# A change to a kernel

A Trainium2 kernel in Tile. Each change is traced through the code before it is run; then its result is given, and at the end why.

## The inputs

From the reference program:

~~~python
D_MODEL = 1024
BATCH = 1
SEQ = 256
DEPTH = 2
HEAD_DIM = 64
A_HEADS = 8
B_HEADS = 4
C_HEADS = 4
A_WIDTH = A_HEADS * HEAD_DIM
B_WIDTH = B_HEADS * HEAD_DIM
C_WIDTH = C_HEADS * HEAD_DIM
MIX_WIDTH = A_WIDTH + B_WIDTH + C_WIDTH
MOBA_BLOCK = 256
MOBA_TOPK = 3
MOBA_QCHUNK = 128
RET_CHUNK = 256
MLSTM_CHUNK = 128
PAD_MULT = 256
CONV_K = 4
RMS_EPS = 1e-6
HEAD_NORM_EPS = 1e-5
ROPE_BASE = 10000.0
SPLIT_SIZES = [A_WIDTH] * 4 + [B_WIDTH] * 4 + [C_WIDTH] * 5 + [C_HEADS, C_HEADS]
N_IN = sum(SPLIT_SIZES)
CTX_LEN = 256
GRID_W = 64
NA_HEADS = 6
NA_WIN_H = 8
NA_WIN_W = 16
NA_QBLK_W = 16
NA_KBLK_W = NA_QBLK_W + NA_WIN_W
SW_HEADS = 6
SW_KV_HEADS = 2
SW_WINDOW = 128
SW_BLOCK = 128
CONV_DIM = 256
CONV_WIDTH = 31
D_FF = 2816
EPS = 1e-6
NEG_INF = -1e30
N_BRANCH = 3
N_MOD = 9
A_DIM = NA_HEADS * HEAD_DIM
B_Q_DIM = SW_HEADS * HEAD_DIM
B_KV_DIM = SW_KV_HEADS * HEAD_DIM
IN_DIM = 3 * A_DIM + B_Q_DIM + 2 * B_KV_DIM + 2 * CONV_DIM + N_BRANCH * D_MODEL
def setup_inputs(seed=0):
    out = dict(first_inputs(seed))
    for name, value in second_inputs(seed + 1).items():
        if name != "x":
            out[name + "_2"] = value
    return out
def setup_inputs(seed=0):
    import zlib
    import numpy as np
    out = dict(_drawn_inputs(seed))
    spreads = {}
    factors = {'conv_b': 4.732,
     'ret_norm_w': 5.351,
     'mlstm_norm_w': 6.667,
     'b_gate_2': 8.0,
     'na_rpb_2': 8.0,
     'sw_sink_2': 8.0,
     'conv_dw_b_2': 6.837,
     'conv_ln_g_2': 3.577,
     'conv_ln_b_2': 8.0}
    for name, (base, spread) in spreads.items():
        noise = np.random.default_rng([zlib.crc32(name.encode()), seed]).standard_normal(out[name].shape)
        drawn = base * np.exp(spread * noise) if base else spread * noise
        out[name] = __import__('jax').numpy.asarray(drawn.astype(out[name].dtype))
    for name, factor in factors.items():
        out[name] = (out[name] * factor).astype(out[name].dtype)
    return out
~~~

## The kernel

This version passes the check below. Parts that the changes do not touch are left out, as marked.

~~~python
from contextlib import ExitStack
import numpy as np
import concourse.bass as bass
import concourse.tile as tile
from concourse import mybir
from concourse._compat import with_exitstack
F32 = mybir.dt.float32
F32R = mybir.dt.float32r
AF = mybir.ActivationFunctionType
OP = mybir.AluOpType
AX = mybir.AxisListType
PSUM = bass.MemoryType.PSUM
# ... lines 13 to 17 left out
PIECE = 1024
# ... lines 19 to 77 left out
def build_order():
    order = []
# ... lines 80 to 107 left out
ADA_FIRST = ({n: (i,) for i, n in enumerate(("bq", "cocg", "bk", "aq1", "ag", "wo0a", "wo1a", "wo0b", "wo1b"))},
             {n: (9 + i,) for i, n in enumerate(("bq", "cocg", "bk", "ak0", "aq0", "ak1", "aq1"))})
# ... lines 110 to 115 left out
def build_chunks(order):
    chunks, cur, n = [], [], 0
    for _, pieces in order:
# ... lines 119 to 127 left out
COLS = [("norm_w", 16), ("final_norm_w", 8), ("ret_norm_w", 4), ("mlstm_norm_w", 4), ("conv_b", 8),
        ("conv_w", 32), ("norm_g_2", 48), ("final_g_2", 8), ("b_gate_2", 48), ("conv_dw_b_2", 4),
        ("conv_ln_g_2", 4), ("conv_ln_b_2", 4), ("conv_dw_w_2", 124), ("b_ada_2", 144), ("gate_bias", 4),
        ("sw_sink_2", 12)]
COL_AT = {}
# ... lines 133 to 137 left out
def _tables():
# ... lines 139 to 164 left out
    row, col = (t // 64).astype(f), (t % 64).astype(f)
    a = np.concatenate([row[:, None] * inv, col[:, None] * inv], -1).astype(f)
# ... lines 167 to 174 left out
def tile_hybrid_then_dit(ctx: ExitStack, tc: tile.TileContext, wst, xT, ctxT, c_d, cols_d, base_d, first_d, heads_d,
                         mix_d, rpb_d, out, dbg=None):
    nc = tc.nc
    PE, ACT, DVE, POOL, SP = nc.tensor, nc.scalar, nc.vector, nc.gpsimd, nc.sync
    order = build_order()
    chunks = build_chunks(order)
    consts = ctx.enter_context(tc.tile_pool(name="consts", bufs=1))
    wraw = ctx.enter_context(tc.tile_pool(name="wraw", bufs=RAW_BUFS))
    wsp = ctx.enter_context(tc.tile_pool(name="wsp", bufs=4))
    psd = ctx.enter_context(tc.tile_pool(name="psd", bufs=4, space=PSUM))
    pss = ctx.enter_context(tc.tile_pool(name="pss", bufs=2, space=PSUM))
    pst = ctx.enter_context(tc.tile_pool(name="pst", bufs=1, space=PSUM))
    pso = ctx.enter_context(tc.tile_pool(name="pso", bufs=1, space=PSUM))
    dps = lambda: psd.tile([128, 512], F32, name="psd")
    sps = lambda: pss.tile([128, 512], F32, name="pss")
    tps = lambda: pst.tile([128, 512], F32, name="pst")
    ops = lambda: pso.tile([128, 512], F32, name="pso")
    class Weights:
        def __init__(self):
            self.where, self.pieces = [], []
            off = 0
            for c, ps in enumerate(chunks):
                n = sum(piece_floats(s) for s in ps)
                at = 0
                for s in ps:
                    self.pieces.append((c, at, s))
                    at += piece_floats(s)
                self.where.append((off, n))
                off += 128 * n
            self.raw, self.parts = {}, {}
            self.loaded = self.split = self.at = 0
            self.late = None
            self.keys = [k for k, ps in order for _ in ps]
# ... lines 208 to 214 left out
        def ahead(self, upto):
            while self.split < min(upto, len(self.pieces)):
                i = self.split
                c, at, s = self.pieces[i]
                while self.loaded <= c:
                    self.load()
                f = piece_floats(s)
                r = self.raw[c]
                if s[0] in "at":
                    self.parts[i] = r
                else:
                    pool, nm = (self.late, "late") if (self.keys[i][0][0], self.keys[i][1][:3]) in LATE else (wsp, "w")
                    hi = pool.tile([128, PIECE], F32R, name=nm + "hi")
                    lo = pool.tile([128, PIECE], F32R, name=nm + "lo")
                    ACT.activation(hi[:, :f], r[:, at:at + f], AF.Copy)
                    DVE.tensor_tensor(lo[:, :f], r[:, at:at + f], hi[:, :f].bitcast(F32), op=OP.subtract)
                    k = len(s[3])
                    self.parts[i] = tuple(x[:, :f].rearrange("p (k c) -> p k c", k=k) for x in (hi, lo))
                self.split += 1
                if i + 1 == len(self.pieces) or self.pieces[i + 1][0] != c:
                    while self.loaded < min(c + RAW_BUFS, len(chunks)):
                        self.load()
        def get(self, key):
            assert self.keys[self.at] == key, (self.keys[self.at], key)
            is_ada = key[0] == "ada"
            self.ahead(self.at + (2 if is_ada else 3))
            self.at += 1
            return self.parts.pop(self.at - 1)
        def count(self, key):
            n = 0
            while self.at + n < len(self.keys) and self.keys[self.at + n] == key:
                n += 1
            return n
    W = Weights()
    class Side:
# ... lines 250 to 253 left out
        def after(self, n, fn):
            self.soon.append([n, fn])
# ... lines 256 to 268 left out
        def hook(self):
# ... lines 270 to 274 left out
            if self.slow is not None:
# ... lines 276 to 278 left out
                self.step()
        def drain(self):
            self.flush()
            while self.step():
                pass
            for _ in self.slow or ():
                pass
            self.slow = None
    side = Side()
# ... lines 288 to 293 stand in the diff
        n = parts[0][0].shape[2] // 128
        return [[tuple(x[:, kk, 128 * d:128 * d + 128] for x in pt) for pt in parts for kk in range(pt[0].shape[1])]
                for d in range(n)]
    def products(outs, ps, rhs, n0, n1):
        rh, rl = rhs
        n = len(outs[0])
        for k in range(n):
            for o, p in zip(outs, ps):
                hi, lo = o[k]
                PE.matmul(p[:, n0:n1], hi, rh[:, k, n0:n1], start=k == 0, stop=False)
                PE.matmul(p[:, n0:n1], hi, rl[:, k, n0:n1], start=False, stop=False)
                PE.matmul(p[:, n0:n1], lo, rh[:, k, n0:n1], start=False, stop=k == n - 1)
            side.hook()
    def dense(key, rhs, n0, n1, kmap=None, ps=None, first=True, last=True):
        rh, rl = [x if isinstance(x, list) else [x[:, i] for i in range(x.shape[1])] for x in rhs]
        k, total = 0, sum(len(p[2][3]) for p in W.pieces[W.at:W.at + W.count(key)])
        for _ in range(W.count(key)):
            hi, lo = W.get(key)
            if ps is None:
                ps = [dps() for _ in range(hi.shape[2] // 128)]
            for kk in range(hi.shape[1]):
                kr = kmap[k] if kmap else k
                for d, p in enumerate(ps):
                    c = slice(d * 128, d * 128 + 128)
                    o = p[:, n0:n1]
                    PE.matmul(o, hi[:, kk, c], rh[kr][:, n0:n1], start=first and k == 0, stop=False)
                    PE.matmul(o, hi[:, kk, c], rl[kr][:, n0:n1], start=False, stop=False)
                    PE.matmul(o, lo[:, kk, c], rh[kr][:, n0:n1], start=False,
                              stop=last and k == total - 1)
                side.hook()
                k += 1
        return ps
    def dense_halves(keys, rhs, halves):
        outs = [blocks(parts_of(k)) for k in keys]
        ps = [[dps() for _ in range(2)] for _ in keys]
        if len(halves) == 1:
            products(sum(outs, []), sum(ps, []), rhs, 0, 256)
        else:
            for s in halves:
                for o, p in zip(outs, ps):
                    products(o, p, rhs, 256 * s, 256 * s + 256)
        return ps
    def dense_tok(key, lhs, toks):
        lh, ll = lhs
        np_ = W.count(key)
        ps = [dps() for _ in toks]
        k = 0
        for _ in range(np_):
            hi, lo = W.get(key)
            for kk in range(hi.shape[1]):
                for p, t in zip(ps, toks):
                    c, p = slice(t, t + 128), p[:, :hi.shape[2]]
                    PE.matmul(p, lh[:, k, c], hi[:, kk], start=k == 0, stop=False)
                    PE.matmul(p, ll[:, k, c], hi[:, kk], start=False, stop=False)
                    PE.matmul(p, lh[:, k, c], lo[:, kk], start=False, stop=k == 7)
                side.hook()
                k += 1
        return ps
# ... lines 352 to 355 left out
    for i in range(4):
        SP.dma_start(XT[:, 2 * i:2 * i + 2, :256], xT[:, 2 * i:2 * i + 2])
        W.load()
    SP.dma_start(base, base_d)
    W.load()
    SP.dma_start(cols[:, 16:], cols_d[:, 16:])
    ident = base[:, 0]
    hh = consts.tile([128, 8, 512], F32R)
    hl = consts.tile([128, 8, 512], F32R)
    ones_d = consts.tile([128, 128], F32)
    ones_c = consts.tile([128, 128], F32)
    DVE.memset(ones_d, 1.0 / D)
    DVE.memset(ones_c, 1.0 / 256)
    eps6 = consts.tile([128, 1], F32)
    eps5 = consts.tile([128, 1], F32)
    one1 = consts.tile([128, 1], F32)
    DVE.memset(eps6, 1e-6)
# ... lines 373 to 375 left out
    ACT.activation(junk, one1, AF.Sqrt)
    ss = consts.tile([128, 512], F32)
    rstd = consts.tile([128, 512], F32)
    tmp_pool = ctx.enter_context(tc.tile_pool(name="tmp", bufs=2))
    tmp = lambda: tmp_pool.tile([128, 512], F32, name="tmp")
    def col(name, i, n=1):
        return cols[:, COL_AT[name] + i:COL_AT[name] + i + n]
    half = lambda h: slice(256 * h, 256 * h + 256)
    def sq_last(k, h):
        t = tmp()[:, :256]
        ACT.activation(t, XT[:, k, half(h)], AF.Square)
        return t
    def sqrt_soon():
        ACT.activation(junk, XT[:, 7, 0:1], AF.Sqrt, bias=one1, scale=0.0)
    def sq_add(k, h):
        c = half(h)
        x = XT[:, k, c]
        if k == 0:
            ACT.activation(ss[:, c], x, AF.Square)
        else:
            t = tmp()
# ... lines 397 to 409 stand in the diff
            PE.transpose(p[:, 128 * i:128 * i + 128], rc[:, i:i + 1].to_broadcast([128, 128]), ident)
    def make_rstd(h, extra=(), keep=True):
        rc = tmp_pool.tile([128, 2], F32, name="rc")
        factors(h, rc, extra)
        p = ops()
        spread(p, rc)
        if keep:
            ACT.activation(rstd[:, half(h)], p[:, :256], AF.Copy)
        return p[:, :256]
# ... lines 419 to 426 left out
    def ada_due(rows, prod):
        v = lambda x: x.rearrange("p (k t) -> p k t", k=4)
        while W.at < len(W.keys) and W.keys[W.at][0] == "ada":
            b = W.keys[W.at][1]
            r = W.get(("ada", b))
            for s in range(2):
                DVE.tensor_tensor_reduce(v(prod()), v(r), rows[s], 1.0, col("b_ada_2", b), op0=OP.mult, op1=OP.add,
                                         accum_out=mods.rearrange("p l c s -> p (l c) s")[:, b, s:s + 1])
    def mod_scale(l, i):
        DVE.scalar_tensor_tensor(gsc[:, l, i], mods[:, l, 24 * i + 8:24 * i + 16], 1.0,
                                 col("norm_g_2", 24 * l + 8 * i, 8)[:, :, None].to_broadcast([128, 8, 2]),
# ... lines 438 to 440 left out
        DVE.tensor_scalar(v, v, 0.5, None, op0=OP.mult)
    def norm_mod(l, i, h, r=None, g=None):
        c = half(h)
        for k in range(8):
            t = tmp()[:, :256]
            sh = mods[:, l, 24 * i + k, h:h + 1]
            gk = gsc[:, l, i, k, h:h + 1] if g is None else g[:, k:k + 1]
            DVE.scalar_tensor_tensor(t, XT[:, k, c], gk, rstd[:, c] if r is None else r,
                                     op0=OP.mult, op1=OP.mult)
            ACT.activation(hh[:, k, c], t, AF.Identity, bias=sh)
            DVE.scalar_tensor_tensor(hl[:, k, c], t, sh, hh[:, k, c].bitcast(F32), op0=OP.add, op1=OP.subtract)
    def residual(l, m, d, p, h):
        c = half(h)
        DVE.scalar_tensor_tensor(XT[:, d, c], p[:, c], mods[:, l, 8 * m + d, h:h + 1], XT[:, d, c],
                                 op0=OP.mult, op1=OP.add)
# ... lines 456 to 461 stand in the diff
            extra = []
            for i, o in enumerate(outs):
                ps = [dps() for _ in range(2)]
                for e in ([[0], [1]] if i == len(outs) - 1 else [[0, 1]]):
                    products([o[j] for j in e], [ps[j] for j in e], rhs, 256 * h, 256 * h + 256)
                for j, p in enumerate(ps):
                    residual(l, m, 2 * i + j, p, h)
                for d in (2 * i, 2 * i + 1):
                    if d >= end - 1 and len(halves) == 1:
                        extra.append(sq_last(d, h))
                    else:
                        sq_add(d, h)
# ... lines 474 to 480 stand in the diff
            fc = es.enter_context(tc.tile_pool(name="fc", bufs=1))
            fw = es.enter_context(tc.tile_pool(name="fw", bufs=2))
            T = fc.tile([128, first_d.shape[1]], F32)
            cos, sin, cmask = T[:, 0:256], T[:, 256:512], T[:, 512:768]
            def table(i, after=None):
                t = fw.tile([128, 384], F32, name="table", bufs=3)
                if after is not None:
                    POOL.tensor_copy(t[:, 0:1], after)
                POOL.dma_start(t, heads_d[i])
# ... lines 490 to 508 left out
            y_parts = ([[x[:, i, 256:] for i in range(8)] for x in (hh, hl)],
# ... lines 510 to 512 left out
            for x in (akp, bkp, ckp):
                POOL.memset(x, 0.0)
# ... lines 515 to 519 left out
            R = (hh, hl)
# ... lines 521 to 525 left out
            ss2 = ss[:, 256:]
            def put_padded(dst, j, p):
                for s in range(2):
                    r = slice(64 * s, 64 * s + 64)
                    DVE.tensor_tensor(dst[r, 2 * j + s, :], p[r, :256], rs[r], op=OP.mult)
            def turned(l, x, blks, w):
                yh, yl = y_parts[l]
                p = tps()
                for i, b in enumerate(blks):
                    for c in range(2):
                        PE.transpose(p[:, 256 * i + 128 * c:256 * i + 128 * c + 128],
                                     x[:, c, 128 * i:128 * i + 128], ident)
                for i, b in enumerate(blks):
                    q = p[:, 256 * i:256 * i + 256]
                    if w is None:
                        split(yh[b], yl[b], q)
                    else:
                        wc = w[:, i:i + 1]
                        ACT.activation(yh[b], q, AF.Copy, scale=wc)
                        DVE.scalar_tensor_tensor(yl[b], q, wc, yh[b].bitcast(F32),
                                                 op0=OP.mult, op1=OP.subtract)
            def head_norm(l, y, f2, f, gate, blks, w):
# ... lines 548 to 555 left out
                yield
                sq = tmp()
                ACT.activation(sq, y.rearrange("p c f -> p (c f)"), AF.Square)
                DVE.tensor_reduce(var, sq.rearrange("p (h e) -> p h e", h=8), axis=AX.X, op=OP.add)
                if f2 is not None:
                    DVE.tensor_tensor(c4(var), c4(var), tok(f2), op=OP.mult)
                ACT.activation(var, var, AF.Sqrt, bias=eps5, scale=1.0 / 64)
                DVE.reciprocal(var, var)
                DVE.tensor_tensor(c4(var), c4(var), tok(f), op=OP.mult)
                yield
# ... lines 566 to 568 left out
                yield
            def mlstm_rows(l, pre):
                t = ops()
                for i in range(2):
                    for c in range(2):
                        PE.transpose(t[0:4, 256 * i + 128 * c:256 * i + 128 * c + 128], pre[:, c, 4 * i:4 * i + 4], ident)
                fb, ib = col("gate_bias", 2 * l), col("gate_bias", 2 * l + 1)
# ... lines 576 to 581 left out
                ACT.activation(nz, nz, AF.Ln, bias=one1[0:4])
                DVE.scalar_tensor_tensor(lf, z, 0.0, nz, op0=OP.min, op1=OP.subtract)
                DVE.tensor_tensor_scan(B, one1[0:4].to_broadcast([4, 256]), lf, 0.0, op0=OP.mult, op1=OP.add)
                DVE.tensor_tensor(a, i_, B, op=OP.subtract)
                DVE.tensor_tensor_scan(nmm, a, a, 0.0, op0=OP.max, op1=OP.max)
                DVE.scalar_tensor_tensor(nm, nmm, -1.0, B, op0=OP.mult, op1=OP.subtract)
                DVE.tensor_scalar(nmm, nmm, -1.0, None, op0=OP.mult)
                def turn():
                    t = ops()
                    for kb in range(2):
                        for i, x in enumerate((a, nmm, nm)):
                            PE.transpose(t[:, 12 * kb + 4 * i:12 * kb + 4 * i + 4], x[:, 128 * kb:128 * kb + 128],
# ... lines 594 to 598 left out
                side.after(13, turn)
            def conv_silu(l, j, p):
                DVE.tensor_tensor(cpad[:, j, 3:], p[:, :256], rs, op=OP.mult)
                c = t256()
                w = lambda i: col("conv_w", 16 * l + 4 * i + j)
                DVE.tensor_scalar(c, cpad[:, j, 0:256], w(0), col("conv_b", 4 * l + j), op0=OP.mult, op1=OP.add)
# ... lines 605 to 607 left out
                ACT.activation(s, c, AF.Tanh, scale=0.5)
                if j < 2:
                    DVE.scalar_tensor_tensor(cqs[:, j], s, 1.0, c, op0=OP.add, op1=OP.mult)
                else:
                    for e in range(2):
                        r = slice(64 * e, 64 * e + 64)
                        DVE.scalar_tensor_tensor(ckp[r, 2 * (j - 2) + e], s[r], 1.0, c[r], op0=OP.add, op1=OP.mult)
            def st_scores(kp, q):
                p = sps()
                PE.matmul(p[:, :256], kp[:, :128], q, start=True, stop=True)
                PE.matmul(p[:, 256:384], kp[:, 128:], q[:, 128:], start=True, stop=True)
                return p
            def pv(o, n, v, scs):
                for s in range(2):
                    for c in range(2):
                        at = (2 * c + s) * n
                        for kb in range(c + 1):
                            q = 128 * c if kb == 0 else 256
                            PE.matmul(o[:, at:at + n], scs[s][:, q:q + 128], v(kb, s), start=kb == 0, stop=kb == c)
                return o[:, :4 * n].rearrange("p (c s e) -> p c s e", c=2, s=2)
            def mlstm(l):
                side.flush()
                for b in range(2):
                    scs = []
                    for s in range(2):
                        h = 2 * b + s
                        pw = ops()
                        for c in range(2):
                            PE.transpose(pw[:, 128 * c:128 * c + 128],
# ... lines 637 to 640 left out
                        ACT.activation(w[:, :256], w[:, :256], AF.Exp, bias=mcol[:, 0, 0, h:h + 1])
                        ACT.activation(w[:, 256:], w[:, 256:], AF.Exp, bias=mcol[:, 1, 0, h:h + 1])
# ... lines 643 to 645 left out
                        yield
                    o = ops()
                    o4 = pv(o, 65, lambda kb, s: cv[:, kb, 2 * b + s], scs)
                    dn = small("dn")[:, :4].rearrange("p (c s) -> p c s", c=2)
                    ACT.activation(dn, o4[:, :, :, 64], AF.Abs, scale=2.0)
# ... lines 651 to 654 left out
                    yield
            def retention(l):
                side.flush()
                for b in range(2):
                    scs = []
                    for s in range(2):
# ... lines 661 to 663 left out
                        for kb, c in enumerate((slice(0, 256), slice(256, 384))):
# ... lines 665 to 667 left out
                        yield
                    o = ops()
                    o4 = pv(o, 64, lambda kb, s: bv[:, kb, 128 * b + 64 * s:128 * b + 64 * s + 64], scs)
                    ACT.activation(yb[:, :, 128 * b:128 * b + 128].rearrange("p c (s e) -> p c s e", s=2), o4, AF.Copy)
                    yield
# ... lines 673 to 757 left out
            extra = (ss[:, 256:],)
# ... lines 759 to 765 left out
            for l in range(2):
# ... lines 767 to 772 left out
                side.after(2, lambda pre=pre: mlstm_rows(l, pre))
                def conv_heads(n, j):
                    for i, p in enumerate(dense((F, n), R, 0, 256)):
                        conv_silu(l, j + i, p)
                def rope_heads(n, dst):
                    for j, p in enumerate(dense((F, n), R, 0, 256)):
# ... lines 779 to 782 left out
                for c, p in enumerate(dense_tok((F, "av"), R, (0, 128))):
                    ACT.activation(av[:, c], p, AF.Copy, scale=rcol[:, c:c + 1])
# ... lines 785 to 787 left out
                for c, p in enumerate(dense_tok((F, "bcv"), R, (0, 128))):
                    ACT.activation(bv[:, c], p[:, :256], AF.Copy, scale=rcol[:, c:c + 1])
                    ACT.activation(cv[:, c, :, :64], p[:, 256:].rearrange("p (h e) -> p h e", h=4), AF.Copy,
                                   scale=rcol[:, c:c + 1])
                side.every = 1.5
                side.add(mlstm(l))
                rope_heads("bq", bqr)
                due()
                for c, p in enumerate(dense_tok((F, "cocg"), R, (0, 128))):
                    ACT.activation(gC[:, c], p, AF.Tanh, scale=hrc[:, c:c + 1])
# ... lines 798 to 801 left out
                side.add(retention(l), heads_c(l))
                for i in range(2):
                    for j, p in enumerate(dense((F, f"ak{i}"), R, 0, 256)):
                        put_padded(akp, 2 * i + j, p)
                    due()
                    for j, p in enumerate(dense((F, f"aq{i}"), R, 0, 256)):
                        DVE.scalar_tensor_tensor(aq[:, 2 * i + j], p[:, :256], 0.125, rs, op0=OP.mult, op1=OP.mult)
                    due()
                    side.add(pipeline(moba_items((2 * i, 2 * i + 1)), 4))
                    if i == 0:
                        side.add(heads_b(l))
# ... lines 813 to 815 left out
                for c, p in enumerate(dense_tok((F, "ag"), R, (0, 128))):
                    gate(gA[:, c], p, c)
                due()
                def gated():
# ... lines 820 to 824 left out
                    for b in range(4):
                        cs = slice(128 * b, 128 * b + 128)
                        DVE.tensor_tensor(ya[:, :, cs], ya[:, :, cs], gA[:, :, cs], op=OP.mult)
                        turned(l, ya[:, :, cs], (b,), None)
                        yield
                side.add(gated())
                for g in range(2):
# ... lines 832 to 836 left out
                    if g == 0:
                        side.drain()
# ... lines 839 to 842 left out
                        sums = (ops(), tps()) if l else None
                    for i, ps in zip(pair, out_ps):
                        dense((F, f"wo{i}b"), y_parts[l], 0, 256, kmap=Y_ORDER[4:], ps=ps, first=False)
                        due()
                        for j, p in enumerate(ps):
# ... lines 848 to 850 left out
                            if l == 0:
                                if d < 7:
                                    sq_add(d, 0)
                                else:
                                    extra = (sq_last(d, 0),)
                            else:
                                sq = t256()
                                ACT.activation(sq, x, AF.Square)
                                for c in range(2):
                                    PE.matmul(sums[c][:, :2], sq[:, 128 * c:128 * c + 128], sqw[:, d],
# ... lines 861 to 868 left out
            for i in range(2):
                ACT.activation(r1[:, i:i + 1], sums[i][:, 0:1], AF.Sqrt, bias=eps6)
# ... lines 871 to 874 left out
            ACT.activation(r2, r2, AF.Sqrt, bias=eps6)
            DVE.reciprocal(r2, r2)
            DVE.tensor_tensor(r2, r2, r1, op=OP.mult)
            p = ops()
# ... lines 879 to 883 left out
            for k in range(8):
                x = XT[:, k, :256]
                DVE.scalar_tensor_tensor(x, x, col("final_norm_w", k), p[:, 256:], op0=OP.mult, op1=OP.mult)
    def pipeline(items, stages):
        for t in range(len(items) + stages - 1):
            for s in reversed(range(stages)):
                i = t - s
                if 0 <= i < len(items) and items[i][s] is not None:
                    items[i][s]()
            yield
    def debug(name, ap):
        if dbg is not None and name in dbg:
            SP.dma_start(dbg[name], ap)
    def ffn(l, w, both, then, final=None):
        i = 0 if w == 1 else 2
        n = 512 if both else 256
        halves = (0, 1) if both else (0,)
        F = ("ffn", l, w)
        with ExitStack() as es:
            fp = es.enter_context(tc.tile_pool(name="ffn", bufs=1))
            ft = es.enter_context(tc.tile_pool(name="ffnt", bufs=2))
            W.late = es.enter_context(tc.tile_pool(name="late", bufs=4))
# ... lines 906 to 911 left out
            def act(j, ps):
                pa, pb = ps
                s = ft.tile([128, 512], F32, name="silu")
                ACT.activation(s[:, :n], pa[:, :n], AF.Silu)
                DVE.tensor_tensor(s[:, :n], pb[:, :n], s[:, :n], op=OP.mult)
                split(ah[:, j % 11, :n], al[:, j % 11, :n], s[:, :n])
            for j in range(22):
                if j < 2:
                    if j == 0:
                        order = (1, 0) if (l, w) == (0, 1) else halves
                        first = dense_halves([(F, "gu0"), (F, "gu1")], (hh, hl), order)
                    act(j, first[j])
                else:
                    act(j, dense((F, f"gu{j}"), (hh, hl), 0, n))
# ... lines 926 to 928 left out
                if j == 21:
                    side.flush()
                if j == 10:
                    mod_half(l, i)
                    for q in range(4):
                        for e, p in enumerate(dense((F, f"dn0{q}"), (ah, al), 0, n)):
                            for h in halves:
                                residual(l, 3 * i + 2, 2 * q + e, p, h)
            for q in range(4):
                for e, p in enumerate(dense((F, f"dn1{q}"), (ah, al), 0, n)):
                    for h in halves:
                        residual(l, 3 * i + 2, 2 * q + e, p, h)
            last_part([(F, f"dn2{q}") for q in range(4)], (ah[:, 7:], al[:, 7:]), halves, l, 3 * i + 2, then, final)
    def mix(l, both, then, between=None):
        n = 512 if both else 256
        F = ("mix", l)
        R = (hh, hl)
        es = ExitStack()
        with es:
            yp = es.enter_context(tc.tile_pool(name="mixy", bufs=1))
            y32 = yp.tile([128, 8, 512], F32)
            gab = yp.tile([128, 14, 512], F32)
            ea = ExitStack()
            with ea:
                ap = ea.enter_context(tc.tile_pool(name="mixa", bufs=1))
                aw = ea.enter_context(tc.tile_pool(name="mixw", bufs=2))
                tab = ap.tile([128, 1024], F32)
                POOL.dma_start(tab, mix_d)
                cos, sin = tab[:, :256], tab[:, 256:512]
                wmask = [tab[:, 512:768], tab[:, 768:1024]]
                qa, qb = y32[:, 0:3], y32[:, 3:6]
                kh = ap.tile([128, 4, 512], F32R)
                kl = ap.tile([128, 4, 512], F32R)
                qpad = ap.tile([128, 2, 2, 2, 128], F32R)
                V = ap.tile([128, 4, 512], F32)
# ... lines 964 to 972 stand in the diff
                    return x[:, :n].rearrange("p (s t) -> p s t", s=hv)
                def conv():
                    for j in range(2):
                        acc = parts(y32[:, 6 + j])
                        w = lambda t: col("conv_dw_w_2", 62 * l + 2 * t + j)
                        DVE.tensor_scalar(acc, upad[:, j, :hv, 0:256], w(0), col("conv_dw_b_2", 2 * l + j),
                                          op0=OP.mult, op1=OP.add)
                        for t in range(1, 31):
                            DVE.scalar_tensor_tensor(acc, upad[:, j, :hv, t:t + 256], w(t), acc,
                                                     op0=OP.mult, op1=OP.add)
                            yield
                    p = ops()
                    for j in range(2):
                        PE.matmul(p[:, :n], ones_c, y32[:, 6 + j, :n], start=j == 0, stop=j == 1)
                    for j in range(2):
                        DVE.tensor_tensor(y32[:, 6 + j, :n], y32[:, 6 + j, :n], p[:, :n], op=OP.subtract)
                    yield
                    sq = [tmp(), tmp()]
                    for j in range(2):
                        ACT.activation(sq[j][:, :n], y32[:, 6 + j, :n], AF.Square)
                    p = ops()
                    for c in range(n // 128):
                        for j in range(2):
                            PE.matmul(p[:, c:c + 1], sq[j][:, 128 * c:128 * c + 128], ones_c[:, 0:1],
                                      start=j == 0, stop=j == 1)
                    rc = aw.tile([128, 4], F32, name="m4", bufs=4)[:, :n // 128]
                    ACT.activation(rc, p[:, :n // 128], AF.Sqrt, bias=eps6)
                    DVE.reciprocal(rc, rc)
                    yield
                    r = ops()
                    spread(r, rc)
                    for j in range(2):
                        yj = y32[:, 6 + j, :n]
# ... lines 1006 to 1011 stand in the diff
                    c0 = 256 if which else 0
                    ks, ke = (256, 512) if which else (0, 512)
                    nk = ke - ks
                    for pr in range(3):
                        for qc in range(2):
                            sts = [{}, {}]
                            for s in range(2):
                                h, st = head(pr, s), sts[s]
                                def s1(h=h, st=st, pr=pr, qc=qc, s=s):
                                    p = sps()
                                    q0 = c0 + 128 * qc
                                    r = slice(64 * s, 64 * s + 64)
                                    t = turns[s] = 1 - turns[s]
                                    qh, ql = qpad[:, s, t, 0], qpad[:, s, t, 1]
                                    qf = q[r, pr, q0:q0 + 128]
                                    POOL.tensor_copy(qh[r], qf)
                                    POOL.tensor_tensor(ql[r], qf, qh[r].bitcast(F32), op=OP.subtract)
                                    k_h, k_l = kh[:, kidx(pr), ks:ke], kl[:, kidx(pr), ks:ke]
                                    PE.matmul(p[:, :nk], qh, k_h, start=True, stop=False)
                                    PE.matmul(p[:, :nk], ql, k_h, start=False, stop=False)
                                    PE.matmul(p[:, :nk], qh, k_l, start=False, stop=True)
# ... lines 1033 to 1037 left out
                                    else:
                                        b = bias(h, qc)
                                        DVE.tensor_reduce(m[:, 1:2], p[:, 256:], axis=AX.X, op=OP.max)
                                        if sink:
                                            DVE.tensor_tensor(m[:, 1:2], m[:, 1:2], col("sw_sink_2", 6 * l + h),
# ... lines 1043 to 1047 left out
                                def s2(h=h, st=st):
                                    p, m = st["p"], st["m"]
                                    P = aw.tile([128, 512], F32, name="P")
                                    ACT.activation(P[:, :nk], p[:, :nk], AF.Exp, bias=m[:, 0:1],
                                                   accum_out=m[:, 1:2])
                                    if sink:
                                        ACT.activation(m[:, 2:3], col("sw_sink_2", 6 * l + h), AF.Exp,
                                                       bias=m[:, 0:1])
# ... lines 1056 to 1059 left out
                                def s3(st=st):
                                    p = tps()
                                    for i in range(nk // 128):
                                        PE.transpose(p[:, 128 * i:128 * i + 128],
                                                     st["P"][:, 128 * i:128 * i + 128], ident)
                                    PT = aw.tile([128, 512], F32, name="PT")
                                    ACT.activation(PT[:, :nk], p[:, :nk], AF.Copy)
                                    st["PT"] = PT
                                def s4(pr=pr, qc=qc, sts=sts):
                                    o = ops()
                                    nb = nk // 128
                                    for i in range(nb):
                                        for e in range(2):
                                            vc = vcol(head(pr, e))
                                            PE.matmul(o[64 * e:64 * e + 64, :128], V[:, ks // 128 + i, vc:vc + 64],
                                                      sts[e]["PT"][:, 128 * i:128 * i + 128],
                                                      start=i == 0, stop=i == nb - 1)
                                    q0 = c0 + 128 * qc
                                    ACT.activation(y32[:, blk0 + pr, q0:q0 + 128], o[:, :128], AF.Copy)
                                items.append((s1, s2, s3, s4 if s else None))
                    return items
                def rpb_bias(h, qc):
                    b = aw.tile([128, 256], F32, name="rpb", bufs=2)
                    i = (l * 6 + h) * 2 + qc
                    POOL.dma_start(b, rpb_d[i])
# ... lines 1085 to 1092 stand in the diff
                    for g in range(4):
                        r, q = (slice(32 * x, 32 * x + 32) for x in (g, g ^ 1))
                        DVE.scalar_tensor_tensor(t[r, 256:], p[q, :256], scale, sin[r], op0=OP.mult, op1=OP.mult)
                    DVE.tensor_tensor(dst, t[:, :256], t[:, 256:], op=OP.add)
                def put_q(dst, j, p, roped):
                    n0 = 256 if roped else 0
                    if n > n0:
                        ACT.activation(dst[:, j, n0:n], p[:, n0:n], AF.Copy, scale=0.125)
                    if roped:
                        rope(p, dst[:, j, :256], 0.125)
                def values():
                    for i, p in enumerate(dense_tok((F, "v"), R, (0, 128, 256, 384))):
                        ACT.activation(V[:, i], p, AF.Copy)
                def keys():
                    p0, p1 = dense((F, "k0"), R, 0, 512)
                    split(kh[:, 0], kl[:, 0], p0)
                    split(kh[:, 1], kl[:, 1], p1)
                    p0, p1 = dense((F, "k1"), R, 0, 512)
                    split(kh[:, 2], kl[:, 2], p0)
                    split(kh[:, 3, 256:], kl[:, 3, 256:], p1[:, 256:])
                    kt = aw.tile([128, 256], F32, name="kt", bufs=1)
                    rope(p1, kt, 1.0)
                    split(kh[:, 3, :256], kl[:, 3, :256], kt)
                def queries(i):
                    p0, p1 = dense((F, f"q{i}"), R, 0, n)
                    (d0, j0), (d1, j1) = (((qa, 0), (qa, 1)), ((qa, 2), (qb, 0)), ((qb, 1), (qb, 2)))[i]
                    put_q(d0, j0, p0, d0 is qb)
                    put_q(d1, j1, p1, d1 is qb)
                if both:
                    for j, (pa, pg) in enumerate(dense_halves([(F, "u0"), (F, "u1")], R, (0, 1))):
                        keep_u(j, pa, pg)
                    side.every = 1
                    side.slow = conv()
                    values()
                    keys()
                    queries(0)
                    queries(1)
                else:
# ... lines 1131 to 1140 stand in the diff
                if both:
                    its += heads(qa, lambda pr, s: 2 * pr + s, lambda pr: pr, lambda h: 64 * h, 0, None, False, 1)
                    queries(2)
                wm = lambda h, qc: wmask[qc]
                hx = lambda pr, s: pr + 3 * s
                kx = lambda pr: 3
                vx = lambda h: 384 + 64 * (h // 3)
                its += heads(qb, hx, kx, vx, 3, wm, True, 0)
                if both:
                    its += heads(qb, hx, kx, vx, 3, None, True, 1)
                side.add(pipeline(its, 4))
                side.every = 1
                for b in range(2):
# ... lines 1154 to 1160 stand in the diff
            with ExitStack() as em:
                mp = em.enter_context(tc.tile_pool(name="mixm", bufs=1))
# ... lines 1163 to 1174 stand in the diff
                    if i == 3:
# ... lines 1176 to 1203 stand in the diff
                for i in range(4):
                    for j, p in enumerate(dense((F, f"wo0{i}"), R, 0, n)):
                        for h in halves:
# ... lines 1207 to 1212 stand in the diff
            if h == 0:
                mod_scale(l, i)
            late = (l, i, h) == (1, 1, 1)
            r = make_rstd(h, extra, keep=late)
            if not late:
                norm_mod(l, i, h, r)
        return then
    for l in range(2):
        both = l == 0
# ... lines 1222 to 1228 left out
    with tc.tile_pool(name="final", bufs=2) as rp:
        turned = []
        def final(d):
            if d == 0:
                turned.extend([sps(), sps(), tps(), ops()])
            xg = rp.tile([128, 256], F32, name="xg")
            ACT.activation(xg, XT[:, d, :256], AF.Copy, scale=col("final_g_2", d))
            for c in range(2):
                PE.transpose(turned[2 * (d // 4) + c][:, 128 * (d % 4):128 * (d % 4) + 128],
                             xg[:, 128 * c:128 * c + 128], ident)
        def store(h, extra):
            rc = tmp_pool.tile([128, 2], F32, name="rc")
            factors(0, rc, extra, p=dps())
            for f in range(2):
                for c in range(2):
                    b = 4 * c + 2 * f
                    r, p = XT[:, b:b + 2, 256:], turned[2 * f + c].rearrange("p (b t) -> p b t", b=2)
                    if c:
                        DVE.tensor_scalar(r, p, rc[:, c:c + 1], None, op0=OP.mult)
                    else:
                        ACT.activation(r, p, AF.Copy, scale=rc[:, c:c + 1])
                    (SP if c else ACT).dma_start(
                        out[128 * c:128 * c + 128, 512 * f:512 * f + 512].rearrange("p (b t) -> p b t", b=2), r)
        ffn(1, 2, False, store, final)
def pack_weights(inputs):
    chunks = build_chunks(build_order())
    total = sum(128 * sum(piece_floats(s) for s in ps) for ps in chunks)
# ... lines 1256 to 1262 left out
    for ps in chunks:
        n = sum(piece_floats(s) for s in ps)
        c = buf[off:off + 128 * n].reshape(128, n)
        at = 0
        for kind, name, layer, rows, cols in ps:
            a = src(name)
            if kind == "t":
                c[:, at:at + D] = a[layer, :, rows[0]:rows[0] + 128].T
                at += D
                continue
            for r in rows:
                starts = r if isinstance(r, tuple) else (r,)
                m128 = 128 // len(starts)
                for c0, m in cols:
                    for j, r0 in enumerate(starts if c0 >= 0 else ()):
                        c[m128 * j:m128 * j + m128, at:at + m] = a[layer, r0:r0 + m128, c0:c0 + m]
                    at += m
        off += 128 * n
    return buf
def pack_cols(inputs):
    out = np.zeros((128, NCOLS), np.float32)
    for name, n in COLS:
        a = np.asarray(inputs[name])
        at = COL_AT[name]
        if name == "gate_bias":
            for l in range(2):
                out[0:4, at + 2 * l] = a[l, 4:8]
                out[0:4, at + 2 * l + 1] = a[l, 0:4]
        elif name == "sw_sink_2":
            out[:, at:at + n] = a.reshape(1, n)
        else:
            out[:, at:at + n] = a.reshape(n, 128).T
# ... lines 1295 to 1331 left out
~~~

## The check

Each version is built for the chip and then run in the instruction-level simulator with its race detector on. The run must end, and the outputs must be finite and agree with the reference within bounds. A version can fail by a data race, a semaphore race, a deadlock, NaN or inf, wrong values, a read of memory that it has not written, or a refusal by the build. The simulator fills memory that was never written with NaN and refuses most reads of bytes that still belong to an earlier tile. Tile gives a tile its slot at its first write; tiles of one tag take their slots in the order in which the code first writes them, while other ready work may be reordered; a deadlock over slots is found when the kernel is built. The race detector takes semaphore waits and drains, with what follows from them, as order. Queue order serves between TensorE's matmuls and transposes, except in the row-tile case below; on another engine it does not order a compute instruction's write after an earlier compute instruction's read, whatever the distance. It also counts as data races, when nothing orders them, two engines on one PSUM bank and 32-partition quadrant, reads included; two matmuls from different row tiles of one tiling mode into one bank and quadrant; and two Pool instructions in which different Q7 cores both read or both write the same 16 partitions, the cores being counted from each operand's start partition. A wait on an engine's compute instruction covers its earlier compute instructions. Most reads of SBUF or PSUM bytes last written under another tensor's name are refused, padding included.

## Change 1, to the kernel above

~~~diff
--- before.py
+++ after.py
@@ -288,6 +288,9 @@
     def split(hi, lo, x, engine=ACT):
         ACT.activation(hi, x, AF.Copy)
         DVE.tensor_tensor(lo, x, hi.bitcast(F32), op=OP.subtract)
+    def half_split(hi, lo, x):
+        ACT.activation(hi, x, AF.Copy, scale=0.5)
+        DVE.scalar_tensor_tensor(lo, x, 0.5, hi.bitcast(F32), op0=OP.mult, op1=OP.subtract)
     def parts_of(key):
         return [W.get(key) for _ in range(W.count(key))]
     def blocks(parts):
@@ -397,13 +400,17 @@
             ACT.activation(t[:, :256], x, AF.Square)
             DVE.tensor_tensor(ss[:, c], ss[:, c], t[:, :256], op=OP.add)
     def factors(h, rc, extra=(), p=None):
-        p = ops() if p is None else p
-        for i in range(2):
-            c = slice(128 * i, 128 * i + 128)
-            parts = [ss[:, half(h)], *extra]
-            for j, x in enumerate(parts):
-                PE.matmul(p[:, i:i + 1], x[:, c], ones_d[:, 0:1], start=j == 0, stop=j == len(parts) - 1)
-        ACT.activation(rc, p[:, :2], AF.Sqrt, bias=eps6)
+        parts = [ss[:, half(h)], *extra]
+        ps = (ops() if p is None else p, tps()) if extra else (ops() if p is None else p,) * 2
+        at = lambda i: ps[i][:, 0:1] if extra else ps[0][:, i:i + 1]
+        for j, x in enumerate(parts):
+            for i in range(2):
+                PE.matmul(at(i), x[:, 128 * i:128 * i + 128], ones_d[:, 0:1], start=j == 0, stop=j == len(parts) - 1)
+        if extra:
+            for i in range(2):
+                ACT.activation(rc[:, i:i + 1], at(i), AF.Sqrt, bias=eps6)
+        else:
+            ACT.activation(rc, ps[0][:, :2], AF.Sqrt, bias=eps6)
         DVE.reciprocal(rc, rc)
     def spread(p, rc):
         for i in range(rc.shape[1]):
@@ -456,6 +463,8 @@
     def last_part(keys, rhs, halves, l, m, then, final=None):
         outs = [blocks(parts_of(k)) for k in keys]
         end = 2 * len(outs) - 1
+        if len(halves) == 1:
+            W.ahead(W.at + 4)
         sqrt_soon()
         final = final or (lambda d: None)
         for h in halves:
@@ -474,7 +483,10 @@
                     final(d)
             if h == 0:
                 W.ahead(W.at + 4)
-            then(h, extra)
+            if len(halves) == 1:
+                then(h, extra)
+            else:
+                side.after(7 if h else 3, lambda h=h, extra=extra: then(h, extra))
     def first_block():
         es = ExitStack()
         with es:
@@ -964,9 +976,9 @@
                 upad = ap.tile([128, 2, 2, 286], F32)
                 nsink = ap.tile([128, 6], F32)
                 DVE.tensor_scalar(nsink, col("sw_sink_2", 6 * l, 6), -1.0, None, op0=OP.mult)
-                DVE.memset(qpad.bitcast(F32), 0.0)
-                DVE.memset(upad[:, :, :, 0:15], 0.0)
-                DVE.memset(upad[:, :, :, 271:286], 0.0)
+                POOL.memset(qpad.bitcast(F32), 0.0)
+                POOL.memset(upad[:, :, :, 0:15], 0.0)
+                POOL.memset(upad[:, :, :, 271:286], 0.0)
                 hv = 2 if both else 1
                 turns = [0, 0]
                 def parts(x):
@@ -1006,6 +1018,11 @@
                         DVE.scalar_tensor_tensor(yj, yj, col("conv_ln_g_2", 2 * l + j), r[:, :n],
                                                  op0=OP.mult, op1=OP.mult)
                         DVE.tensor_scalar(yj, yj, col("conv_ln_b_2", 2 * l + j), None, op0=OP.add)
+                    yield
+                    for j in range(2):
+                        yj = y32[:, 6 + j, :n]
+                        ACT.activation(sq[j][:, :n], yj, AF.Tanh, scale=0.5)
+                        DVE.scalar_tensor_tensor(yj, sq[j][:, :n], 1.0, yj, op0=OP.add, op1=OP.mult)
                     yield
                 def heads(q, head, kidx, vcol, blk0, bias, sink, which):
                     items = []
@@ -1085,8 +1102,8 @@
                     return b
                 def keep_u(j, pa, pg):
                     s = tmp()
-                    ACT.activation(s[:, :n], pg[:, :n], AF.Sigmoid)
-                    DVE.tensor_tensor(upad[:, j, :hv, 15:271], parts(pa), parts(s), op=OP.mult)
+                    ACT.activation(s[:, :n], pg[:, :n], AF.Tanh, scale=0.5)
+                    DVE.scalar_tensor_tensor(upad[:, j, :hv, 15:271], parts(s), 1.0, parts(pa), op0=OP.add, op1=OP.mult)
                 def rope(p, dst, scale):
                     t = tmp()
                     DVE.scalar_tensor_tensor(t[:, :256], p[:, :256], scale, cos, op0=OP.mult, op1=OP.mult)
@@ -1131,10 +1148,10 @@
                     for j in range(2):
                         keep_u(j, *dense((F, f"u{j}"), R, 0, n))
                     between()
+                    for i in range(3):
+                        queries(i)
                     side.every = 1
                     side.slow = conv()
-                    for i in range(3):
-                        queries(i)
                     values()
                     keys()
                 its = heads(qa, lambda pr, s: 2 * pr + s, lambda pr: pr, lambda h: 64 * h, 0, rpb_bias, False, 0)
@@ -1154,7 +1171,7 @@
                     for i in range(4 - b):
                         for j, p in enumerate(dense((F, f"g{b}{i}"), R, 0, n)):
                             d = 2 * i + j
-                            ACT.activation(gab[:, 8 * b + d, :n], p[:, :n], AF.Identity,
+                            ACT.activation(gab[:, 8 * b + d, :n], p[:, :n], AF.Tanh, scale=0.5,
                                            bias=col("b_gate_2", 24 * l + 8 * b + d))
                 side.drain()
                 debug(f"mixy{l}", y32)
@@ -1163,12 +1180,8 @@
                 mt = em.enter_context(tc.tile_pool(name="mixt", bufs=3))
                 yh = mp.tile([128, 8, 512], F32R)
                 yl = mp.tile([128, 8, 512], F32R)
-                for j in (6, 7):
-                    s = tmp()
-                    ACT.activation(s[:, :n], y32[:, j, :n], AF.Sigmoid)
-                    DVE.tensor_tensor(y32[:, j, :n], y32[:, j, :n], s[:, :n], op=OP.mult)
                 for j in (6, 7, 0, 1, 2, 3, 4, 5):
-                    split(yh[:, j, :n], yl[:, j, :n], y32[:, j, :n])
+                    (half_split if j > 5 else split)(yh[:, j, :n], yl[:, j, :n], y32[:, j, :n])
                 ms = lambda: mt.tile([128, 512], F32, name="ms", bufs=6)
                 for i in range(4):
                     gates = [gab[:, 8 * b + 2 * i:8 * b + 2 * i + 2, :n] for b in range(2 if i < 3 else 1)]
@@ -1176,28 +1189,26 @@
                         last = mp.tile([128, 2, 512], F32)
                         gates.append(last[:, :, :n])
                         for j, p in enumerate(dense((F, "g13"), R, 0, n)):
-                            ACT.activation(gates[1][:, j], p[:, :n], AF.Identity,
+                            ACT.activation(gates[1][:, j], p[:, :n], AF.Tanh, scale=0.5,
                                            bias=col("b_gate_2", 24 * l + 14 + j))
                     gcs = []
                     for j, p in enumerate(dense((F, f"g2{i}"), R, 0, n)):
                         d = 2 * i + j
                         g = ms()
-                        ACT.activation(g[:, :n], p[:, :n], AF.Sigmoid, bias=col("b_gate_2", 24 * l + 16 + d))
+                        ACT.activation(g[:, :n], p[:, :n], AF.Tanh, scale=0.5, bias=col("b_gate_2", 24 * l + 16 + d))
                         gcs.append(g)
-                    for gs in gates:
-                        ACT.activation(gs, gs, AF.Sigmoid)
                     for j, p in enumerate(dense((F, f"oc{i}"), (yh[:, 6:8], yl[:, 6:8]), 0, n)):
-                        DVE.tensor_tensor(gcs[j][:, :n], p[:, :n], gcs[j][:, :n], op=OP.mult)
+                        DVE.scalar_tensor_tensor(gcs[j][:, :n], gcs[j][:, :n], 1.0, p[:, :n], op0=OP.add, op1=OP.mult)
                     for b, nm in enumerate(("oa", "ob")):
                         rr = (yh[:, 3 * b:3 * b + 3], yl[:, 3 * b:3 * b + 3])
                         for j, p in enumerate(dense((F, f"{nm}{i}"), rr, 0, n)):
                             t = ms()
-                            DVE.tensor_tensor(t[:, :n], p[:, :n], gates[b][:, j], op=OP.mult)
+                            DVE.scalar_tensor_tensor(t[:, :n], gates[b][:, j], 1.0, p[:, :n], op0=OP.add, op1=OP.mult)
                             dst = gab[:, 2 * i + j, :n] if b else gcs[j][:, :n]
                             DVE.tensor_tensor(dst, gcs[j][:, :n], t[:, :n], op=OP.add)
                     if i == 3:
                         for d in range(8):
-                            split(hh[:, d, :n], hl[:, d, :n], gab[:, d, :n])
+                            half_split(hh[:, d, :n], hl[:, d, :n], gab[:, d, :n])
             with ExitStack() as ew:
                 W.late = ew.enter_context(tc.tile_pool(name="late", bufs=4))
                 halves = (0, 1) if both else (0,)
@@ -1207,6 +1218,8 @@
                             residual(l, 5, 2 * i + j, p, h)
                 last_part([(F, f"wo1{i}") for i in range(4)], (hh[:, 4:], hl[:, 4:]), halves, l, 5, then)
     first_block()
+    for x in (col("b_gate_2", 0, 48), col("conv_dw_w_2", 0, 124)):
+        DVE.tensor_scalar(x, x, 0.5, None, op0=OP.mult)
     debug("first", XT[:, :, :256])
     def next_norm(l, i):
         def then(h, extra):
~~~

### Trace

1. Inventory of the diff.
- `half_split` is new: ACT writes `hi = 0.5*x`, DVE writes `lo = 0.5*x - hi`.
- `factors`: when `extra` is non-empty, its two columns go to two PSUM tiles, `p` (or `ops()`) and a new `tps()`. The loops are swapped, and there are two Sqrt instructions in that case.
- `last_part`: an extra `W.ahead(W.at + 4)` for one half. With two halves, `then` is deferred by `side.after(7 if h else 3, ...)`.
- The `qpad` and `upad` memsets move from DVE to POOL.
- `conv` gains a Tanh stage that reuses `sq`. `keep_u`, the gates and the final splits go from Sigmoid to Tanh with factors of two.
- In the one-half mix, `queries` moves ahead of `conv`.
- `b_gate_2` (48 columns) and `conv_dw_w_2` (124 columns) are halved in place after `first_block`.

2. Is the tanh algebra right? sigmoid(x) = 0.5(1+tanh(x/2)). The gates compute tanh(0.5p + b/2), with b halved by `DVE.tensor_scalar(x, x, 0.5, ...)`. All three branch terms become (1+tanh)*p, twice the old value, and `half_split(hh[:, d, :n], ...)` takes the factor back. `keep_u` stores 2u, the halved taps undo that, and `conv_dw_b_2` stays unscaled, as it should. The SiLU part leaves y*(1+tanh(y/2)), and `half_split if j > 5` halves exactly blocks 6 and 7. The 48 and 124 columns match `COLS`. The values agree.

3. Are the halved columns scaled before anyone reads them? The statement stands right after `first_block()`, and the printed readers of both names are in `mix`, which is called later. Tile orders the write before the reads.

4. New operands. `half_split` on DVE has two SBUF tensor inputs. The new `scalar_tensor_tensor(gcs.., 1.0, p..)` has one SBUF and one PSUM input; so does `keep_u`, with `parts(s)` in SBUF and `parts(pa)` in PSUM. The PSUM rule in the Trainium skill allows a VectorE instruction at most one PSUM tensor input, and each of these has at most one. POOL memsets go to SBUF only, and Tile adds their semaphores. These are legal.

5. Does the deferral let a reader of `hh` be traced before its norm? After half 0, `then(0)` fires 3 hooks into half 1's products. For `wo1`, with 4 k-steps, these give 4+4+4+8 = 20 hooks, so it fires there. It writes half 0 of `hh`, while those products read `256 * h` with h = 1. `then(1)` fires after 7 hooks of the next consumer. `dense_halves` with order (0, 1) spends 8 hooks on each of two keys in half 0 first, so half 1 is written before its first read. In the one-half layer-1 mix, `u0` and `u1` give 16 hooks before `between()`, so `rstd` is kept by then. The body of `Side` is partly left out; the printed counts show no early read.

6. Does reusing `sq` in `conv` over two yields starve `tmp`, which has two slots? `conv` has 60 tap yields before `sq`. With both halves, the dense hooks up to the end of `queries(2)` number 8*6 = 48. With one half, the last rope, in `keys`, is after 24. At one conv step per hook the ropes come first; the stepping lines are left out. The Tanh itself does not need a rope's `tmp`. Nothing printed forms a cycle here.

7. Now `factors` with `extra`. The accumulation groups lie in two banks, so one `start` does not clear the other's bits, and each group runs from j = 0 to its own stop. Numerically that is sound. Without `extra`, there is one matmul per column with start and stop both set; a clear touches bits only, so column 0 keeps its data.

8. Who else holds `pst`, which has `bufs=1`? The last call is `ffn(1, 2, False, store, final)`. `final(0)` does `turned.extend([sps(), sps(), tps(), ops()])`. `final(d)` transposes into `turned[2 * (d // 4) + c]`: d = 0..3 fill `turned[0]` and `turned[1]` (both `sps` slots), d = 4..7 fill `turned[2]`, the `tps` tile, and `turned[3]`, the `ops` tile. So the only `pst` slot is taken from d = 4 on.

9. When is that slot freed? In `store`, for f = 1, c = 0, by `ACT.activation(r, p, AF.Copy, scale=rc[:, c:c + 1])` reading `turned[2]`. That needs `rc`, which is made above it by `factors(0, rc, extra, p=dps())`.

10. Is `extra` non-empty there? `last_part` has four keys, so `end = 2*4 - 1 = 7`. With `len(halves) == 1`, d = 6 and d = 7 satisfy `d >= end - 1` and append `sq_last`. So `extra` has two entries, and `ps = (p, tps())` is taken: `p` is the given `dps()` tile, the second is a fresh `tps`.

11. Follow it. The first write of the fresh tile is `PE.matmul(at(1), x[:, 128:256], ...)` at j = 0. It needs the one `pst` slot, held by `turned[2]`. That slot is released only after the ACT copy reading `turned[2]`. The copy reads `rc[:, 0:1]`, last written by `DVE.reciprocal(rc, rc)` over both columns, which needs `ACT.activation(rc[:, 1:2], at(1), AF.Sqrt, ...)`, which reads the fresh tile. The chain closes on itself. Could reordering help? Both ends are data dependencies, and `turned[2]` is first written earlier in code order, so no schedule breaks it. The old `factors` used only the `dps` tile here and had no such loop.

12. Another caller with `extra`: `make_rstd` takes `ops()` and `tps()`, reads both before `spread`, and holds neither across code that needs its result. The added `W.ahead(W.at + 4)` asks for four pieces of `wsp`, which has 4 slots; the four tiles of `outs` sit in the `late` pool if their keys are in `LATE`, which is left out. No certain fault follows.

13. Weighing: the algebra, operands and deferral hold on the printed lines. The `pst` cycle in the final `store` is certain on every schedule and should be found as a slot deadlock while the kernel is built, before any value is produced. The forecast is a deadlock.

Verdict before the run: it deadlocks (chance of passing: 3 in 100).

### Result

The version deadlocked.

~~~text
DeadlockException: Deadlock detected!
Tile pst_21133 (needed by I-21135, InstMatmult from kernel.py::408) is waiting for a slot of tag 'pst' (without tag= or offset=, a tile's tag is its name) of pool 'pst' (bufs=1); all of that tag's slots are held by pst_20994.
If the tiles on a line above must be live at the same time, raise bufs= for their tag or give some of them another tag.
  line 1340, in kernel: with tile.TileContext(nc) as tc:
~~~

## Trying a fix

Step 11 found this fault. `pst_20994` is `turned[2]`; `pst_21133` is the second tile of `factors`, and `I-21135` its first `PE.matmul`. Pool `pst` has `bufs=1`. The second column needs a bank outside `pst` whenever the caller supplies `p`; `store` is the only such printed call.

~~~diff
--- before.py
+++ after.py
@@ -402,5 +402,5 @@
     def factors(h, rc, extra=(), p=None):
         parts = [ss[:, half(h)], *extra]
-        ps = (ops() if p is None else p, tps()) if extra else (ops() if p is None else p,) * 2
+        ps = ((ops(), tps()) if p is None else (p, dps())) if extra else (ops() if p is None else p,) * 2
         at = lambda i: ps[i][:, 0:1] if extra else ps[0][:, i:i + 1]
         for j, x in enumerate(parts):
~~~

In `store` both columns now lie in `psd`, which has four slots. The `dps` tiles of the last products are released by `residual`, which does not wait for `rc`, so two slots come free while `turned` stays live. The two columns keep separate banks, and `make_rstd` is unchanged. The PSUM total stays at eight banks. The remaining risk is a second fault hidden by the build failure, likely in the deferred `then` or the Pool memsets, whose surroundings are partly left out. Chance of passing: 85 in 100.

The patched version passed the check.

The run confirms that the build no longer deadlocks and that the two separate banks, the deferral and the plain `W.ahead(W.at + 4)` pass together; the patched version was not run on a chip. The patch cures the fault for the check. It gives up no part of the change: one more `psd` slot is taken in `store`, and callers without `p` keep `ops()` and `tps()`. No other printed call passes `p`.

## Why change 1 failed

The deciding rule is that a tag's slot is reused only after the readers of its old tile; the check's description gives slots at first write and finds such a deadlock at build, and the code supplies the cycle. Before the change, `factors` put both columns into the one `dps` tile that `store` passed, so it asked for no `pst` slot while `turned` was held.

On a chip. The build stops while the instructions are being ordered, so no program exists and nothing reaches a chip.

The trace in hindsight. Steps 8 to 11 decided it, and they hold: the held `turned[2]`, its release, the two `extra` entries and the closed chain. The counts hold on recounting: 4+4+4+8 = 20 hooks, 60 tap yields against 8*6 = 48, d = 6 and 7 for `extra`. Steps 5, 6 and 12 lean on left-out lines of `Side` and on `LATE`, as those steps partly say. The patched version keeps the deferral, the reuse of `sq` in `conv` and the added `W.ahead(W.at + 4)` as written, so all three pass in the simulator there.

To carry over. When a shared helper gains another tile of a pool's tag, list at each call site the tiles of that tag that still hold slots. If no slot is left, check whether a use that must come before one is released depends on the helper's own result.
